# A change to a kernel

A Trainium2 kernel in Tile. Each change is traced through the code before it is run; then its result is given, and at the end why.

## The inputs

From the reference program:

~~~python
D_MODEL = 1024
BATCH = 1
SEQ = 1024
DEPTH = 2
MLA_HEADS = 8
QK_NOPE_DIM = 128
QK_ROPE_DIM = 64
V_HEAD_DIM = 128
Q_LORA_RANK = 384
KV_LORA_RANK = 256
ROPE_THETA = 10000.0
Q_BLOCK = 128
FOURIER_GROUPS = 4
FOURIER_GROUP_DIM = 128
FOURIER_WIDTH = FOURIER_GROUPS * FOURIER_GROUP_DIM
EVEN_IN_WIDTH = Q_LORA_RANK + KV_LORA_RANK + QK_ROPE_DIM + FOURIER_WIDTH
EVEN_MIX_WIDTH = MLA_HEADS * V_HEAD_DIM + FOURIER_WIDTH
SGU_CHUNK = 128
SGU_GROUPS = 8
SGU_WIDTH = 2 * D_MODEL
SGU_GROUP_DIM = SGU_WIDTH // SGU_GROUPS
D_FF = ((8 * D_MODEL + 3 * 256 - 1) // (3 * 256)) * 256
N_EVEN = (DEPTH + 1) // 2
N_ODD = DEPTH // 2
DN_ALPHA = (2 * DEPTH) ** 0.25
DN_BETA = (8 * DEPTH) ** -0.25
LN_EPS = 1e-5
RMS_EPS = 1e-6
kernel_name = "hybrid_mla_fnet_sgu_deepnorm_encoder"
_drawn_inputs = setup_inputs
def setup_inputs(seed: int = 0) -> dict:
    key = jax.random.key(seed)
    ks = jax.random.split(key, 24)
    def nrm(k, shape, scale):
        return jax.random.normal(k, shape, jnp.float32) * scale
    def gain(k, shape):
        return 1.0 + 0.02 * jax.random.normal(k, shape, jnp.float32)
    def small(k, shape):
        return 0.02 * jax.random.normal(k, shape, jnp.float32)
    E, O, L = N_EVEN, N_ODD, DEPTH
    return {
        "x": jax.random.normal(ks[0], (BATCH, SEQ, D_MODEL), jnp.float32),
        "even_w_in": nrm(ks[1], (E, D_MODEL, EVEN_IN_WIDTH), D_MODEL ** -0.5),
        "even_q_norm": gain(ks[2], (E, Q_LORA_RANK)),
        "even_w_uq": nrm(ks[3], (E, Q_LORA_RANK, MLA_HEADS * (QK_NOPE_DIM + QK_ROPE_DIM)), Q_LORA_RANK ** -0.5),
        "even_kv_norm": gain(ks[4], (E, KV_LORA_RANK)),
        "even_w_uk": nrm(ks[5], (E, KV_LORA_RANK, MLA_HEADS * QK_NOPE_DIM), KV_LORA_RANK ** -0.5),
        "even_w_uv": nrm(ks[6], (E, KV_LORA_RANK, MLA_HEADS * V_HEAD_DIM), KV_LORA_RANK ** -0.5 * DN_BETA),
        "even_w_out": nrm(ks[7], (E, EVEN_MIX_WIDTH, D_MODEL), EVEN_MIX_WIDTH ** -0.5 * DN_BETA),
        "odd_w_in": nrm(ks[8], (O, D_MODEL, 2 * SGU_WIDTH), D_MODEL ** -0.5),
        "odd_sgu_norm_g": gain(ks[9], (O, SGU_WIDTH)),
        "odd_sgu_norm_b": small(ks[10], (O, SGU_WIDTH)),
        "odd_w_spatial": nrm(ks[11], (O, SGU_GROUPS, SGU_CHUNK, SGU_CHUNK), SGU_CHUNK ** -0.5),
        "odd_b_spatial": gain(ks[12], (O, SGU_GROUPS, SGU_CHUNK)),
        "odd_w_out": nrm(ks[13], (O, SGU_WIDTH, D_MODEL), SGU_WIDTH ** -0.5 * DN_BETA),
        "mix_ln_g": gain(ks[14], (L, D_MODEL)),
        "mix_ln_b": small(ks[15], (L, D_MODEL)),
        "ffn_w_gate": nrm(ks[16], (L, D_MODEL, D_FF), D_MODEL ** -0.5),
        "ffn_w_up": nrm(ks[17], (L, D_MODEL, D_FF), D_MODEL ** -0.5 * DN_BETA),
        "ffn_w_down": nrm(ks[18], (L, D_FF, D_MODEL), D_FF ** -0.5 * DN_BETA),
        "ffn_ln_g": gain(ks[19], (L, D_MODEL)),
        "ffn_ln_b": small(ks[20], (L, D_MODEL)),
    }
def setup_inputs(seed=0):
    import zlib
    import numpy as np
    out = dict(_drawn_inputs(seed))
    spreads = {}
    factors = {'even_q_norm': 8.0,
     'even_w_uq': 5.425,
     'even_kv_norm': 8.0,
     'even_w_uk': 5.743,
     'even_w_uv': 4.923,
     'odd_sgu_norm_g': 8.0,
     'odd_sgu_norm_b': 8.0,
     'odd_b_spatial': 8.0}
    for name, (base, spread) in spreads.items():
        noise = np.random.default_rng([zlib.crc32(name.encode()), seed]).standard_normal(out[name].shape)
        drawn = base * np.exp(spread * noise) if base else spread * noise
        out[name] = __import__('jax').numpy.asarray(drawn.astype(out[name].dtype))
    for name, factor in factors.items():
        out[name] = (out[name] * factor).astype(out[name].dtype)
    return out
~~~

## The kernel

This version passes the check below. Parts that the changes do not touch are left out, as marked.

~~~python
import math
from contextlib import ExitStack
import numpy as np
import concourse.bass as bass
import concourse.tile as tile
from concourse import mybir
from concourse.masks import make_identity
F32 = mybir.dt.float32
F32R = mybir.dt.float32r
AF = mybir.ActivationFunctionType
ALU = mybir.AluOpType
AX = mybir.AxisListType
P = 128
D = 1024
S = 1024
NT = S // P
HEADS = 8
QL = 384
KVL = 256
NOPE = 128
ROPE = 64
FG = 4
FD = 128
DFF = 2816
SGU = 2048
ALPHA = 4.0 ** 0.25
LN_EPS = 1e-5
RMS_EPS = 1e-6
QUICK = 6
LAG = 3
SCALE = (NOPE + ROPE) ** -0.5
# ... lines 32 to 60 left out
    def cols(w, width=P, kn=8):
        k, n = w.shape
        w = w.reshape(k // (kn * P), kn, P, n // width, width).transpose(3, 0, 2, 1, 4)
        return c(w.reshape(-1, P, kn * width))
# ... lines 65 to 99 left out
class Trunk:
    def __init__(self, tc, aps, out, dump=None, upto=99):
        self.tc, self.nc, self.a, self.out = tc, tc.nc, aps, out
        self.dump, self.upto = dump or {}, upto
        self.uid = 0
    def name(self, s):
        self.uid += 1
        return f"{s}{self.uid}"
    def pool(self, name, side, bufs=1):
        return self.tc.tile_pool(name=self.name(name), bufs=bufs, side=side, reuse_waits="tile")
    def sub(self, out, a, b):
        self.nc.vector.tensor_tensor(out, a, b, op=ALU.subtract)
    def split(self, hi, lo, src, eng=None):
        self.nc.scalar.copy(hi, src)
        (eng or self.nc.vector).tensor_tensor(lo, src, hi.bitcast(F32), op=ALU.subtract)
    def mm3(self, ps, l, r, start, stop):
        (lh, ll), (rh, rl) = l, r
        mm = self.nc.tensor.matmul
        mm(ps, lh, rh, start=start, stop=False)
        mm(ps, lh, rl, start=False, stop=False)
        mm(ps, ll, rh, start=False, stop=stop)
    def mm_bank(self, shape=(P, 512)):
        return self.ps.tile(list(shape), F32, tag="mm", name=self.name("mm"), bufs=4)
    def s_bank(self, shape=(P, 2, 512)):
        return self.ps.tile(list(shape), F32, tag="S", name=self.name("S"), bufs=2)
    def raw(self, src):
        nraw, _, width = self.wbufs
        r = self.wp.tile([P, width], F32, tag="raw", name=self.name("raw"), bufs=nraw)
        r = r[:, :src.shape[1]]
        self.last_x = self.nc.sync.dma_start(r, src).ins
        return r
    def unit(self, src, kn=None, eng=None):
        r = self.raw(src)
        n = src.shape[1]
        hi, lo = (t[:, :n] for t in self.wpair())
        self.split(hi, lo, r, eng)
        if kn is None:
            return hi, lo
        return tuple(t.rearrange("p (k c) -> p k c", k=kn) for t in (hi, lo))
    def open_weights(self, es, raw, split, width=1024):
        self.wp = es.enter_context(self.pool("wts", "left"))
        self.wbufs = raw, split, width
        self.wcycle, self.wcount = [(self.wp, split)], 0
    def more_weights(self, es, side, n):
        b = (self.wp, self.wbufs[1])
        x = (es.enter_context(self.pool("wtx", side)), n)
        self.wcycle, self.wcount = ([b, b, x] if n == 2 else [b, b, b, b, x]), 0
    def less_weights(self):
        self.wcycle, self.wcount = self.wcycle[:1], 0
    def wpair(self):
        pool, bufs = self.wcycle[self.wcount % len(self.wcycle)]
        self.wcount += 1
        return tuple(pool.tile([P, 1024], F32R, tag=t, name=self.name(t), bufs=bufs) for t in ("whi", "wlo"))
    def to_xT(self, src, t, xT, small=False):
        nc = self.nc
        hi, lo = xT[t // 4]
        c = slice((t % 4) * P, (t % 4 + 1) * P)
        n = 4 if small else 8
        for k0 in range(0, 8, n):
            ps = self.mm_bank((P, 4, P)) if small else self.s_bank((P, 8, P))
            for k in range(n):
                nc.tensor.transpose(ps[:, k, :], src[:, (k0 + k) * P:(k0 + k + 1) * P], self.ident)
            self.split(hi[:, k0:k0 + n, c], lo[:, k0:k0 + n, c], ps)
    def xT_tiles(self, pool):
        return [tuple(pool.tile([P, 8, 512], F32R, tag=f"x{h}{b}", name=self.name("xT")) for h in "hl") for b in range(2)]
    def projT(self, ps, u, xT, tb, off=0, kn=8, width=P):
        hi, lo = u
        xh, xl = xT[tb]
        for k in range(kn):
            c = slice(off, off + width)
            self.mm3(ps, (hi[:, k, c], lo[:, k, c]), (xh[:, k, :], xl[:, k, :]), k == 0, k == kn - 1)
    def dstep(self, pages, units, first, end=None):
        nc = self.nc
        n = len(pages)
        for t in range(NT):
            for c in range(2):
                ps = self.mm_bank()
                tc_, cc = slice(t * P, (t + 1) * P), slice(c * 512, (c + 1) * 512)
                for i, ((ph, pl), (wh, wl)) in enumerate(zip(pages, units)):
                    self.mm3(ps, (ph[:, tc_], pl[:, tc_]), (wh[:, cc], wl[:, cc]), i == 0, i == n - 1)
                if first:
                    nc.vector.scalar_tensor_tensor(self.acc[t][:, cc], self.acc[t][:, cc], ALPHA, ps, ALU.mult, ALU.add)
                else:
                    nc.vector.tensor_tensor(self.acc[t][:, cc], self.acc[t][:, cc], ps, op=ALU.add)
            if end is None:
                continue
            gb, xT, store, ahead = end
            self.ln_tile(self.acc[t], gb, t, xT is None)
            if store is not None:
                store(t)
            if t == 3 and ahead is not None:
                self.ahead = ahead()
            if xT is not None and t >= LAG:
                self.to_xT(self.acc[t - LAG], t - LAG, xT)
        if end is not None and end[1] is not None:
            self.pending = [lambda t=t: self.to_xT(self.acc[t], t, end[1], True) for t in range(NT - LAG, NT)]
    def pend(self):
        if self.pending:
            self.pending.pop(0)()
    def load_gb(self, pool, layer, i):
        g, b = self.a["ln_g"][layer, i], self.a["ln_b"][layer, i]
        gt = pool.tile([P, D], F32, tag="g", name=self.name("g"))
        bt = pool.tile([P, D], F32, tag="b", name=self.name("b"))
        self.nc.sync.dma_start(gt, g.partition_broadcast(P))
        self.nc.sync.dma_start(bt, b.partition_broadcast(P))
        return gt, bt
    def rstd_of(self, out, var, eps, mul=None):
        nc = self.nc
        n = out.shape[1]
        if mul is None:
            nc.vector.tensor_scalar(out, var, eps, None, op0=ALU.add)
        else:
            nc.vector.tensor_scalar(out, var, mul, eps, op0=ALU.mult, op1=ALU.add)
        nc.gpsimd.tensor_tensor(out, out, self.mhalf[:, :n], op=ALU.pow)
    def ln_tile(self, x, gb, t, final):
        nc = self.nc
        st = self.small.tile([P, 2, 6], F32, tag="st", name=self.name("st"))
        mv = self.small.tile([P, 2], F32, tag="mv", name=self.name("mv"))
        rs = self.small.tile([P, 1], F32, tag="rs", name=self.name("rs"))
# ... lines 219 to 222 left out
        if final or t >= QUICK:
            n = 512 if final and t == NT - 1 else D
            for c in range(0, D, n):
                c = slice(c, c + n)
                nc.vector.scalar_tensor_tensor(x[:, c], x[:, c], mv[:, 0:1], gb[0][:, c], ALU.subtract, ALU.mult)
                nc.vector.scalar_tensor_tensor(x[:, c], x[:, c], rs, gb[1][:, c], ALU.mult, ALU.add)
                if final:
                    nc.sync.dma_start(self.out[0, t * P:(t + 1) * P, c], x[:, c])
            return
        nm = self.small.tile([P, 1], F32, tag="lm", name=self.name("lm"))
        nc.vector.tensor_scalar(nm, mv[:, 0:1], rs, -1.0, op0=ALU.mult, op1=ALU.mult)
        nc.scalar.activation(x, x, AF.Identity, bias=nm, scale=rs)
        nc.vector.tensor_tensor(x, x, gb[0], op=ALU.mult)
        nc.gpsimd.tensor_tensor(x, x, gb[1], op=ALU.add)
    def run(self):
        tc, nc, a = self.tc, self.nc, self.a
        with ExitStack() as top:
            self.ps = top.enter_context(tc.tile_pool(name="psum", bufs=2, space=bass.MemoryType.PSUM))
            dr = top.enter_context(tc.tile_pool(name="dram", bufs=1, space=bass.MemoryType.DRAM))
            cp = top.enter_context(self.pool("const", "left"))
            self.small = top.enter_context(self.pool("small", "left", bufs=4))
            self.ident = cp.tile([P, P], F32, name="ident")
            make_identity(nc, self.ident)
            self.ones = cp.tile([P, P], F32, name="ones")
            nc.vector.memset(self.ones, 1.0)
            nc.scalar.copy(self.small.tile([P, 1], F32, tag="nm", name="warm"), self.ones[:, 0:1])
            self.mhalf = cp.tile([P, 8], F32, name="mhalf")
            nc.vector.memset(self.mhalf, -0.5)
            mix = [dr.tile([P, S], F32, name=f"mix{i}") for i in range(12)]
            xs = [dr.tile([P, D], F32, name=f"xs{i}") for i in range(NT)]
            self.pending, self.ahead = [], None
            self.even_front(mix)
            if self.upto <= 1:
                return
            self.open_weights(top, 3, 4)
            self.open_weights(top, 3, 4)
            with ExitStack() as e1:
                xp = e1.enter_context(self.pool("xT1", "right"))
                late = ExitStack()
                with ExitStack() as e2:
                    self.more_weights(e2, "left", 2)
                    self.mlp_pools(e2, "left", late, "right")
                    xT = self.out_proj(mix, xp)
                    xT2 = self.xT_tiles(xp)
                    store = lambda t: nc.gpsimd.dma_start(xs[t], self.acc[t])
                    self.ffn(0, xT, xT2, store, lambda: [self.unit(a["o_v"][i], 4, nc.gpsimd) for i in range(2)])
                self.less_weights()
                vt = self.pool("vt", "left")
                tpages = self.odd_front(xT2, vt.__enter__(), late)
            with ExitStack() as e2:
                self.more_weights(e2, "right", 1)
                self.mlp_pools(e2, "right", e2, "right")
                for t in range(NT):
                    nc.gpsimd.dma_start(self.acc[t], xs[t])
                self.odd_out(tpages, vt)
                self.ffn(1, self.xT3, None, None, None)
                self.xp3.__exit__(None, None, None)
    def dump_tiles(self, name, tiles):
        if name in self.dump:
            for i, t in enumerate(tiles):
                self.nc.sync.dma_start(self.dump[name][i * P:(i + 1) * P, :], t)
    def mlp_pools(self, es, side, late, late_side):
        self.hp = es.enter_context(self.pool("h", side, bufs=4))
        ap = es.enter_context(self.pool("acc", side))
        lp = late.enter_context(self.pool("acl", late_side))
        self.acc = [(ap if t < NT - LAG else lp).tile([P, D], F32, name=self.name("acc")) for t in range(NT)]
        self.gbp = es.enter_context(self.pool("gb", side))
        self.tp = es.enter_context(self.pool("mt", side, bufs=2))
    def hpair(self):
        return tuple(self.hp.tile([P, S], F32R, tag=t, name=self.name(t)) for t in ("hhi", "hlo"))
    def even_front(self, mix):
        nc, a = self.nc, self.a
        col = lambda i: self.unit(a["w_in"][i], 8)
        with ExitStack() as keep:
            self.open_weights(keep, 3, 3)
            cn = keep.enter_context(self.pool("cn", "left"))
            rc = cn.tile([P, S], F32, name="rope_c")
            rs = cn.tile([P, S], F32, name="rope_s")
            pair = lambda n: (cn.tile([P, S], F32R, name=n + "h"), cn.tile([P, S], F32R, name=n + "l"))
            cq = [pair(f"cq{i}") for i in range(3)]
            ckv = [pair(f"ckv{i}") for i in range(2)]
            kr = pair("kr")
            gq = cn.tile([P, 3], F32, name="gq")
            gkv = cn.tile([P, 2], F32, name="gkv")
            with ExitStack() as fs:
                fp = fs.enter_context(self.pool("fefo", "left"))
                fe = [fp.tile([P, 512], F32, name=f"fe{i}") for i in range(FG)]
                fo = [fp.tile([P, 512], F32, name=f"fo{i}") for i in range(FG)]
                f512 = fp.tile([P, FG], F32, name="f512")
                chan = fp.tile([P, 2, 66], F32, name="chan")
                with ExitStack() as es:
                    xp = es.enter_context(self.pool("xT0", "right"))
                    xT = self.xT_tiles(xp)
                    rp = es.enter_context(self.pool("craw", "right"))
                    craw = lambda: rp.tile([P, S], F32, tag="craw", name=self.name("craw"), bufs=3)
                    def load_x(tb, kc):
                        r = self.raw(a["xT"][tb, kc]) if tb else craw()
                        if tb == 0:
                            nc.sync.dma_start(r, a["xT"][tb, kc])
                        r = r.rearrange("p (k c) -> p k c", k=2)
                        hi, lo = xT[tb]
                        k = slice(kc * 2, kc * 2 + 2)
                        self.split(hi[:, k, :], lo[:, k, :], r)
                    first = [self.wpair()]
                    r0 = self.wp.tile([P, 1024], F32, tag="raw", name=self.name("raw"), bufs=3)
                    r1 = self.wp.tile([P, 1024], F32, tag="raw", name=self.name("raw"), bufs=3)
                    for h in range(2):
                        c = slice(h * 512, h * 512 + 512)
                        nc.sync.dma_start(r0[:, c], a["w_in"][0][:, c])
                        nc.sync.dma_start(r1[:, c], a["xT"][0, 0][:, c])
# ... lines 333 to 335 left out
                    load_x(0, 1)
                    first.append(col(1))
                    load_x(0, 2)
                    load_x(0, 3)
                    first.append(col(2))
                    nc.gpsimd.dma_start(gq, a["g_q"])
                    nc.gpsimd.dma_start(gkv, a["g_kv"])
                    nc.vector.tensor_scalar(gq, gq, SCALE, None, op0=ALU.mult)
                    kvr = [craw(), craw()]
                    for tb in range(2):
                        c = slice(tb * 512, (tb + 1) * 512)
                        pss = [self.mm_bank() for _ in first]
                        for k in range(8):
                            if tb == 1 and k % 2 == 0:
                                load_x(1, k // 2)
                            xh, xl = xT[tb]
                            for ps, (hi, lo) in zip(pss, first):
                                self.mm3(ps, (hi[:, k, :], lo[:, k, :]), (xh[:, k, :], xl[:, k, :]), k == 0, k == 7)
                        for i in range(2):
                            nc.scalar.copy(kvr[i][:, c], pss[i])
                        if tb == 0:
                            kr0 = self.rotate_a(rp, pss[2])
                            continue
                        with self.tc.issue_after(self.last_x):
                            nc.sync.dma_start(rc, a["t_rope_c"])
                            nc.sync.dma_start(rs, a["t_rope_s"])
                            nc.sync.dma_start(chan, a["t_chan"].rearrange("p (b c) -> p b c", b=2))
                        c0 = slice(0, 512)
                        rr = self.rotate_b(kr0, rc[:, c0], rs[:, c0])
                        self.split(kr[0][:, c0], kr[1][:, c0], rr)
                        rr = self.rotate(rp, pss[2], rc[:, c], rs[:, c])
                        self.split(kr[0][:, c], kr[1][:, c], rr)
                    def fold(g):
                        u = col(6 + g)
                        up = rp.tile([P, 512], F32, tag="fr", name=self.name("fr"), bufs=2)
                        ps0, ps1 = self.mm_bank(), self.mm_bank()
                        self.projT(ps0, u, xT, 0)
                        self.projT(ps1, u, xT, 1)
                        nc.scalar.copy(up, ps1)
                        rev = up[:, 511:0:-1]
                        nc.vector.tensor_tensor(fe[g][:, 1:512], ps0[:, 1:512], rev, op=ALU.add)
                        nc.vector.tensor_tensor(fo[g][:, 1:512], ps0[:, 1:512], rev, op=ALU.subtract)
                        nc.vector.tensor_copy(fe[g][:, 0:1], ps0[:, 0:1])
                        nc.vector.memset(fo[g][:, 0:1], 0.0)
                        nc.vector.tensor_copy(f512[:, g:g + 1], up[:, 0:1])
                    qr = []
                    def q_latent(i):
                        u = col(3 + i)
                        qr.append(craw())
                        for tb in range(2):
                            ps = self.mm_bank()
                            self.projT(ps, u, xT, tb)
                            nc.scalar.copy(qr[i][:, tb * 512:(tb + 1) * 512], ps)
                    kv = self.rms(kvr, gkv, ckv, rp)
                    next(kv)
                    fold(0)
                    next(kv)
                    q_latent(0)
                    next(kv)
                    q_latent(1)
                    q_latent(2)
                    qn = self.rms(qr, gq, cq, rp)
                    next(qn)
                    fold(1)
                    next(qn)
                    fold(2)
                    next(qn)
                    fold(3)
                self.fourier(fe, fo, f512, chan, mix)
            self.attention(cq, ckv, kr, rc, rs, mix)
    def rotate_a(self, pool, ps):
        nc = self.nc
        t = pool.tile([P, 512], F32, tag="rt", name=self.name("rt"))
        w = pool.tile([P, 512], F32, tag="rw", name=self.name("rw"))
        nc.scalar.copy(t, ps)
        for b in range(4):
            nc.sync.dma_start(w[b * 32:(b + 1) * 32, :], t[(b ^ 1) * 32:((b ^ 1) + 1) * 32, :])
        return t, w
    def rotate_b(self, tw, c, s):
        nc = self.nc
        t, w = tw
        nc.gpsimd.tensor_tensor(t, t, c, op=ALU.mult)
        nc.gpsimd.tensor_tensor(w, w, s, op=ALU.mult)
        nc.vector.tensor_tensor(t, t, w, op=ALU.add)
        return t
    def rotate(self, pool, ps, c, s):
        return self.rotate_b(self.rotate_a(pool, ps), c, s)
    def rms(self, craw, gain, dst, rp):
        nc, n = self.nc, len(craw)
        sq = [rp.tile([P, S], F32, tag="sq", name=self.name("sq"), bufs=2) for i in range(2)]
        for i in range(n):
            nc.scalar.square(sq[min(i, 1)], craw[i])
            if i > 0:
                nc.gpsimd.tensor_tensor(sq[0], sq[0], sq[1], op=ALU.add)
        yield
        ms = self.mm_bank((P, NT, 2))
        for t in range(NT):
            nc.tensor.matmul(ms[:, t, :], sq[0][:, t * P:(t + 1) * P], self.ones[:, :2], start=True, stop=True)
        msb = self.small.tile([P, NT], F32, tag="ms", name=self.name("msb"))
        self.rstd_of(msb, ms[:, :, 0], RMS_EPS, mul=1.0 / (n * P))
        dgs = [rp.tile([P, 4, P], F32, tag=t, name=self.name("dg")) for t in ("rt", "rw")]
        for t in range(NT):
            nc.vector.tensor_scalar(dgs[t // 4][:, t % 4, :], self.ident, msb[:, t:t + 1], None, op0=ALU.mult)
        yield
        for tb in range(2):
            c = slice(tb * 512, (tb + 1) * 512)
            ps = self.mm_bank()
            nc.tensor.matmul(ps, self.ones, dgs[tb].rearrange("p t c -> p (t c)"), start=True, stop=True)
            for i in range(n):
                nc.vector.scalar_tensor_tensor(craw[i][:, c], craw[i][:, c], gain[:, i:i + 1], ps, ALU.mult, ALU.mult)
                self.split(dst[i][0][:, c], dst[i][1][:, c], craw[i][:, c])
        yield
    def fourier(self, fe, fo, f512, chan, mix):
        nc, a = self.nc, self.a
        H = FD // 2
        with ExitStack() as es:
            gp = es.enter_context(self.pool("gf", "right"))
            T = lambda shape, dt, name: gp.tile(shape, dt, name=self.name(name))
# ... lines 454 to 458 left out
            one = T([1, 2], F32R, "one")
            nc.gpsimd.dma_start(alt_f, a["t_alt"])
            nc.gpsimd.dma_start(altc_f, a["t_altc"])
            nc.vector.tensor_copy(alt, alt_f)
            nc.vector.tensor_copy(altc, altc_f)
            nc.vector.tensor_copy(one, self.ones[0:1, 0:2])
            gst, gstm = pair([1, FG * H], "gst"), pair([1, FG], "gstm")
            for k, src in ((0, fe), (1, fo)):
# ... lines 467 to 523 left out
            for i in range(2):
                for j in range(2):
                    y = gp.tile([P, S], F32, tag="yT", name=self.name("yT"), bufs=3)
# ... lines 527 to 529 left out
                    nc.vector.tensor_copy(y[:, 512:513], pc[:, i, 0:1])
                    page = mix[8 + 2 * i + j]
                    if j == 0:
                        nc.sync.dma_start(page, y)
                    else:
                        for x in range(2):
                            nc.sync.dma_start(page[x * H + 1:(x + 1) * H, :], y[x * H + 1:(x + 1) * H, :])
                            nc.sync.dma_start(page[x * H:x * H + 1, :], ym[2 * i + x:2 * i + x + 1, :])
    def attention(self, cq, ckv, kr, rc, rs, mix):
        nc, a = self.nc, self.a
        with ExitStack() as es:
            ap = es.enter_context(self.pool("attn", "right"))
            T = lambda shape, dt, tag, bufs=1: ap.tile(shape, dt, tag=tag, name=self.name(tag), bufs=bufs)
            st = {}
            def weights(hp):
                st[hp] = {"ur": self.unit(a["w_uqr"][hp], 3), "un": self.unit(a["w_uqn"][hp], 3), "ukv": self.unit(a["w_ukv"][hp], 2)}
            def up(ps, u, n, c, src, tb):
                s = slice(tb * 512, (tb + 1) * 512)
                for k in range(n):
                    self.mm3(ps, (u[0][:, k, c], u[1][:, k, c]), (src[k][0][:, s], src[k][1][:, s]), k == 0, k == n - 1)
            def rope(hp, tb):
                d = st[hp]
                if tb == 0:
                    d["qs"] = [T([P, S], F32R, "qs", 3) for h in range(2)]
                s = slice(tb * 512, (tb + 1) * 512)
                ps = self.mm_bank()
                up(ps, d["ur"], 3, slice(0, P), cq, tb)
                d["rot"] = self.rotate_a(ap, ps)
            def rope2(hp, tb):
                d = st[hp]
                s = slice(tb * 512, (tb + 1) * 512)
                rr = self.rotate_b(d["rot"], rc[:, s], rs[:, s])
                lo = T([P, 512], F32R, "rl")
                for h in range(2):
                    p = slice(h * 64, (h + 1) * 64)
                    qs = d["qs"][h]
                    self.split(qs[p, s], lo[p, :], rr[p, :])
                    o = slice((1 - h) * 64, (2 - h) * 64)
                    nc.sync.dma_start(qs.bitcast(F32)[o, s], lo.bitcast(F32)[p, :])
            def qk(hp, h, which, tb):
                d = st[hp]
                if tb == 0:
                    d[which, h] = tuple(T([P, S], F32R, f"{which}{x}{h}") for x in "hl")
                s = slice(tb * 512, (tb + 1) * 512)
                c = slice(h * P, (h + 1) * P)
                ps = self.mm_bank()
                if which == "q":
                    up(ps, d["un"], 3, c, cq, tb)
                else:
                    up(ps, d["ukv"], 2, c, ckv, tb)
                self.split(d[which, h][0][:, s], d[which, h][1][:, s], ps)
            def val(hp, t2):
                d = st[hp]
                if t2 == 0:
                    d["v"] = [tuple(T([P, NT, P], F32R, f"v{x}", 3) for x in "hl") for h in range(2)]
                ps = self.mm_bank((P, 2, 256))
                u = d["ukv"]
                for i in range(2):
                    s = slice((t2 * 2 + i) * P, (t2 * 2 + i + 1) * P)
                    for k in range(2):
                        self.mm3(ps[:, i, :], (ckv[k][0][:, s], ckv[k][1][:, s]), (u[0][:, k, 256:512], u[1][:, k, 256:512]), k == 0, k == 1)
                for h in range(2):
                    vh, vl = d["v"][h]
                    tt = slice(t2 * 2, t2 * 2 + 2)
                    self.split(vh[:, tt, :], vl[:, tt, :], ps[:, :, h * P:(h + 1) * P])
            def scores(hp, h, qt):
                d = st[hp]
                s = slice(qt * P, (qt + 1) * P)
                sc = self.s_bank()
                q, kk, qs = d["q", h], d["k", h], d["qs"][h]
                passes = [(q[0], kk[0]), (q[0], kk[1]), (q[1], kk[0]), (qs, kr[0]), (qs, kr[1])]
                for kb in range(2):
                    for i, (l, r) in enumerate(passes):
                        nc.tensor.matmul(sc[:, kb, :], l[:, s], r[:, kb * 512:(kb + 1) * 512], start=i == 0, stop=i == 4)
                nm = self.small.tile([P, 1], F32, tag="nm", name=self.name("nm"))
                den = self.small.tile([P, 1], F32, tag="den", name=self.name("den"))
                nc.vector.tensor_reduce(nm, sc, axis=AX.XY, op=ALU.max, negate=True)
                p = T([P, S], F32, "p", 2)
                nc.scalar.activation(p, sc.rearrange("p a b -> p (a b)"), AF.Exp, bias=nm, accum_out=den)
                nc.vector.reciprocal(den, den)
                nc.vector.tensor_scalar(p, p, den, None, op0=ALU.mult)
                d["p", h, qt] = p
            def turn(hp, h, qt):
                d = st[hp]
                if qt % 2 == 0:
                    d["pt"] = [tuple(T([P, 4, 256], F32R, f"pt{x}", 3) for x in "hl") for half in range(2)]
                p, pt = d.pop(("p", h, qt)), d["pt"]
                for half in range(2):
                    ps = self.mm_bank((P, 4, P))
                    for k in range(4):
                        kt = half * 4 + k
                        nc.tensor.transpose(ps[:, k, :], p[:, kt * P:(kt + 1) * P], self.ident)
                    o = slice((qt % 2) * P, (qt % 2 + 1) * P)
                    self.split(pt[half][0][:, :, o], pt[half][1][:, :, o], ps)
                if qt % 2 == 1:
                    d["ptr", h, qt // 2] = pt
            def pv(hp, h, qb):
                d = st[hp]
                if qb % 2 == 0:
                    d["page", h] = T([P, 512], F32, "page")
                page, pt = d["page", h], d.pop(("ptr", h, qb))
                ps = self.mm_bank((P, 256))
                vh, vl = d["v"][h]
                for kt in range(NT):
                    ph, pl = (t[:, kt % 4, :] for t in pt[kt // 4])
                    self.mm3(ps, (vh[:, kt, :], vl[:, kt, :]), (ph, pl), kt == 0, kt == NT - 1)
                nc.scalar.copy(page[:, (qb % 2) * 256:(qb % 2 + 1) * 256], ps)
                if qb % 2 == 1:
                    nc.gpsimd.dma_start(mix[hp * 2 + h][:, (qb // 2) * 512:(qb // 2 + 1) * 512], page)
            def front(hp):
                qks = [lambda tb=tb, w=w: qk(hp, 0, w, tb) for w in "qk" for tb in range(2)]
                return [lambda: rope(hp, 0), qks[0], lambda: rope2(hp, 0), lambda: rope(hp, 1), qks[1], lambda: rope2(hp, 1), qks[2], qks[3]] + [lambda t=t: val(hp, t) for t in range(4)]
            def back(hp):
                return [lambda tb=tb, w=w: qk(hp, 1, w, tb) for w in "qk" for tb in range(2)]
            items = [(hp, h, qt) for hp in range(HEADS // 2) for h in range(2) for qt in range(NT)]
            weights(0)
            for f in front(0):
                f()
            side = []
            for i in range(len(items) + 3):
                if i < len(items):
                    hp, h, qt = items[i]
                    if qt == 0 and h == 0:
                        side += back(hp)
                    if qt == 0 and h == 1 and hp + 1 < HEADS // 2:
                        weights(hp + 1)
                        side += front(hp + 1)
                    scores(hp, h, qt)
                    left = max(1, NT - 1 - qt)
                    for _ in range(-(-len(side) // left)):
                        side.pop(0)()
                if 1 <= i <= len(items):
                    turn(*items[i - 1])
                if i >= 3 and (i - 3) % 2 == 1:
                    hp, h, qt = items[i - 3]
                    pv(hp, h, qt // 2)
        self.dump_dram("mix", mix)
    def dump_dram(self, name, tiles):
        if name in self.dump:
            for i, t in enumerate(tiles):
                self.nc.sync.dma_start(self.dump[name][i * P:(i + 1) * P, :], t)
    def out_proj(self, mix, xp):
        nc, a = self.nc, self.a
        for t in range(NT):
            nc.gpsimd.dma_start(self.acc[t], a["x"][t * P:(t + 1) * P, :])
        gb = self.load_gb(self.gbp, 0, 0)
        xT = self.xT_tiles(xp)
        order = [8, 9, 10, 11, 0, 1, 2, 3, 4, 5, 6, 7]
        groups = [order[i:i + 2] for i in range(0, 8, 2)] + [order[8:]]
        for gi, ks in enumerate(groups):
            pages, units = [], []
            for k in ks:
                units.append(self.unit(a["w_out"][k]))
                r = self.raw(mix[k])
                h = self.hpair()
                self.split(h[0], h[1], r)
                pages.append(h)
            end = (gb, xT, None, lambda: self.first_units(0, 2)) if gi == len(groups) - 1 else None
            self.dstep(pages, units, gi == 0, end)
        self.dump_tiles("x0", self.acc)
        return xT
    def first_units(self, layer, n):
        return [self.unit(self.a[w][layer, 0], 8, self.nc.gpsimd) for w in ("w_gate", "w_up")[:n]]
    def ffn(self, layer, xT, xT_next, store, ahead):
        nc, a = self.nc, self.a
        wg, wu, wd = a["w_gate"][layer], a["w_up"][layer], a["w_down"][layer]
        gb = self.load_gb(self.gbp, layer, 1)
        pages = {}
        def gate_up(js):
            us = []
            for j in js:
                pages[j] = self.hpair()
                for w in (wg, wu):
                    if self.ahead:
                        us.append(self.ahead.pop(0))
                    else:
                        us.append(self.unit(w[j], 8, nc.gpsimd if self.pending else None))
            for tb in range(2):
                for i, j in enumerate(js):
                    ps = self.s_bank()
                    self.projT(ps[:, 0, :], us[2 * i], xT, tb)
                    self.pend()
                    self.projT(ps[:, 1, :], us[2 * i + 1], xT, tb)
                    self.pend()
                    c = slice(tb * 512, (tb + 1) * 512)
                    sg = self.tp.tile([P, 512], F32, tag="sg", name=self.name("sg"))
                    nc.scalar.activation(sg, ps[:, 0, :], AF.Silu)
                    nc.vector.tensor_tensor(sg, sg, ps[:, 1, :], op=ALU.mult)
                    self.split(pages[j][0][:, c], pages[j][1][:, c], sg)
        nj = DFF // P
        groups = [(j, j + 1) for j in range(0, nj - 4, 2)] + [tuple(range(nj - 4, nj))]
        gate_up((0, 1))
        done = 2
        for gi, js in enumerate(groups):
            while done < min(nj, js[-1] + 2):
                gate_up((done,))
                done += 1
            units = [self.unit(wd[j]) for j in js]
            end = (gb, xT_next, store, ahead) if gi == len(groups) - 1 else None
            self.dstep([pages[j] for j in js], units, gi == 0, end)
    def odd_front(self, xT, vp, late):
        nc, a = self.nc, self.a
        with ExitStack() as es:
            sp = es.enter_context(self.pool("stat", "left"))
            T = lambda shape, dt, tag, bufs=1: sp.tile(shape, dt, tag=tag, name=self.name(tag), bufs=bufs)
            V = lambda: vp.tile([P, 2048], F32, tag="vt", name=self.name("vt"), bufs=9)
            st = T([P, NT, 8, 6], F32, "st")
            vs, units = [], {}
            def v_tiles(g, ts):
                if g not in units:
                    units[g] = self.ahead or [self.unit(a["o_v"][g * 2 + i], 4, nc.gpsimd if g == 1 else None) for i in range(2)]
                    self.ahead = None
                    vs.append(V().rearrange("p (n c) -> p n c", n=NT))
                for t in ts:
                    ps = self.mm_bank((P, 256))
                    xh, xl = xT[t // 4]
                    s = slice((t % 4) * P, (t % 4 + 1) * P)
                    for k in range(8):
                        wh, wl = units[g][k // 4]
                        self.mm3(ps, (xh[:, k, s], xl[:, k, s]), (wh[:, k % 4, :], wl[:, k % 4, :]), k == 0, k == 7)
                    nc.scalar.activation(vs[g][:, t, :], ps, AF.Gelu)
# ... lines 751 to 764 left out
            T = lambda shape, dt, tag, bufs=1: op.tile(shape, dt, tag=tag, name=self.name(tag), bufs=bufs)
# ... lines 766 to 804 left out
        groups = [(j, j + 1) for j in range(0, 12, 2)] + [(12, 13, 14, 15)]
        for gi, js in enumerate(groups):
# ... lines 807 to 819 left out
def trunk(tc, aps, out, dump=None, upto=99):
    Trunk(tc, aps, out, dump, upto).run()
def kernel(**inputs):
    import concourse.bacc as bacc
    from concourse.bass_utils import run_bass_kernel_spmd
    nc = bacc.Bacc("TRN2", target_bir_lowering=False, num_devices=1)
    arrays = {**layouts(inputs), **tables()}
    aps = {n: nc.dram_tensor(n, v.shape, mybir.dt.from_np(v.dtype), kind="ExternalInput").ap() for n, v in arrays.items()}
    out = nc.dram_tensor("out", (1, S, D), F32, kind="ExternalOutput").ap()
    with tile.TileContext(nc) as tc:
        trunk(tc, aps, out)
    r = run_bass_kernel_spmd(nc, [arrays], core_ids=[0])
    return r.results[0]["out"]
~~~

## The check

Each version is built for the chip and then run in the instruction-level simulator with its race detector on. The run must end, and the outputs must be finite and agree with the reference within bounds. A version can fail by a data race, a semaphore race, a deadlock, NaN or inf, wrong values, a read of memory that it has not written, or a refusal by the build. The simulator fills memory that was never written with NaN and refuses most reads of bytes that still belong to an earlier tile. Tile gives a tile its slot at its first write; tiles of one tag take their slots in the order in which the code first writes them, while other ready work may be reordered; a deadlock over slots is found when the kernel is built. The race detector takes semaphore waits and drains, with what follows from them, as order. Queue order serves between TensorE's matmuls and transposes, except in the row-tile case below; on another engine it does not order a compute instruction's write after an earlier compute instruction's read, whatever the distance. It also counts as data races, when nothing orders them, two engines on one PSUM bank and 32-partition quadrant, reads included; two matmuls from different row tiles of one tiling mode into one bank and quadrant; and two Pool instructions in which different Q7 cores both read or both write the same 16 partitions, the cores being counted from each operand's start partition. A wait on an engine's compute instruction covers its earlier compute instructions. Most reads of SBUF or PSUM bytes last written under another tensor's name are refused, padding included.

## Change 1, to the kernel above

~~~diff
--- before.py
+++ after.py
@@ -240,6 +240,7 @@
             self.ps = top.enter_context(tc.tile_pool(name="psum", bufs=2, space=bass.MemoryType.PSUM))
             dr = top.enter_context(tc.tile_pool(name="dram", bufs=1, space=bass.MemoryType.DRAM))
             cp = top.enter_context(self.pool("const", "left"))
+            self.open_weights(top, 3, 4)
             self.small = top.enter_context(self.pool("small", "left", bufs=4))
             self.ident = cp.tile([P, P], F32, name="ident")
             make_identity(nc, self.ident)
@@ -254,7 +255,6 @@
             self.even_front(mix)
             if self.upto <= 1:
                 return
-            self.open_weights(top, 3, 4)
             self.open_weights(top, 3, 4)
             with ExitStack() as e1:
                 xp = e1.enter_context(self.pool("xT1", "right"))
@@ -294,7 +294,6 @@
         nc, a = self.nc, self.a
         col = lambda i: self.unit(a["w_in"][i], 8)
         with ExitStack() as keep:
-            self.open_weights(keep, 3, 3)
             cn = keep.enter_context(self.pool("cn", "left"))
             rc = cn.tile([P, S], F32, name="rope_c")
             rs = cn.tile([P, S], F32, name="rope_s")
@@ -365,11 +364,13 @@
                         self.split(kr[0][:, c0], kr[1][:, c0], rr)
                         rr = self.rotate(rp, pss[2], rc[:, c], rs[:, c])
                         self.split(kr[0][:, c], kr[1][:, c], rr)
-                    def fold(g):
+                    def fold(g, between=None):
                         u = col(6 + g)
                         up = rp.tile([P, 512], F32, tag="fr", name=self.name("fr"), bufs=2)
                         ps0, ps1 = self.mm_bank(), self.mm_bank()
                         self.projT(ps0, u, xT, 0)
+                        if between is not None:
+                            next(between)
                         self.projT(ps1, u, xT, 1)
                         nc.scalar.copy(up, ps1)
                         rev = up[:, 511:0:-1]
@@ -388,7 +389,7 @@
                             nc.scalar.copy(qr[i][:, tb * 512:(tb + 1) * 512], ps)
                     kv = self.rms(kvr, gkv, ckv, rp)
                     next(kv)
-                    fold(0)
+                    fold(0, kv)
                     next(kv)
                     q_latent(0)
                     next(kv)
@@ -396,7 +397,7 @@
                     q_latent(2)
                     qn = self.rms(qr, gq, cq, rp)
                     next(qn)
-                    fold(1)
+                    fold(1, qn)
                     next(qn)
                     fold(2)
                     next(qn)
@@ -414,7 +415,7 @@
     def rotate_b(self, tw, c, s):
         nc = self.nc
         t, w = tw
-        nc.gpsimd.tensor_tensor(t, t, c, op=ALU.mult)
+        nc.vector.tensor_tensor(t, t, c, op=ALU.mult)
         nc.gpsimd.tensor_tensor(w, w, s, op=ALU.mult)
         nc.vector.tensor_tensor(t, t, w, op=ALU.add)
         return t
@@ -422,15 +423,17 @@
         return self.rotate_b(self.rotate_a(pool, ps), c, s)
     def rms(self, craw, gain, dst, rp):
         nc, n = self.nc, len(craw)
-        sq = [rp.tile([P, S], F32, tag="sq", name=self.name("sq"), bufs=2) for i in range(2)]
-        for i in range(n):
-            nc.scalar.square(sq[min(i, 1)], craw[i])
-            if i > 0:
-                nc.gpsimd.tensor_tensor(sq[0], sq[0], sq[1], op=ALU.add)
-        yield
         ms = self.mm_bank((P, NT, 2))
-        for t in range(NT):
-            nc.tensor.matmul(ms[:, t, :], sq[0][:, t * P:(t + 1) * P], self.ones[:, :2], start=True, stop=True)
+        for tb in range(2):
+            c = slice(tb * 512, (tb + 1) * 512)
+            sq = [rp.tile([P, 512], F32, tag=t, name=self.name("sq")) for t in ("rt", "rw")]
+            for i in range(n):
+                nc.scalar.square(sq[min(i, 1)], craw[i][:, c])
+                if i > 0:
+                    nc.vector.tensor_tensor(sq[0], sq[0], sq[1], op=ALU.add)
+            yield
+            for t in range(4):
+                nc.tensor.matmul(ms[:, tb * 4 + t, :], sq[0][:, t * P:(t + 1) * P], self.ones[:, :2], start=True, stop=True)
         msb = self.small.tile([P, NT], F32, tag="ms", name=self.name("msb"))
         self.rstd_of(msb, ms[:, :, 0], RMS_EPS, mul=1.0 / (n * P))
         dgs = [rp.tile([P, 4, P], F32, tag=t, name=self.name("dg")) for t in ("rt", "rw")]
@@ -559,13 +562,13 @@
                 d = st[hp]
                 s = slice(tb * 512, (tb + 1) * 512)
                 rr = self.rotate_b(d["rot"], rc[:, s], rs[:, s])
-                lo = T([P, 512], F32R, "rl")
+                lo = d["rot"][1]
                 for h in range(2):
                     p = slice(h * 64, (h + 1) * 64)
                     qs = d["qs"][h]
                     self.split(qs[p, s], lo[p, :], rr[p, :])
                     o = slice((1 - h) * 64, (2 - h) * 64)
-                    nc.sync.dma_start(qs.bitcast(F32)[o, s], lo.bitcast(F32)[p, :])
+                    nc.sync.dma_start(qs.bitcast(F32)[o, s], lo[p, :])
             def qk(hp, h, which, tb):
                 d = st[hp]
                 if tb == 0:
@@ -625,17 +628,14 @@
                     d["ptr", h, qt // 2] = pt
             def pv(hp, h, qb):
                 d = st[hp]
-                if qb % 2 == 0:
-                    d["page", h] = T([P, 512], F32, "page")
-                page, pt = d["page", h], d.pop(("ptr", h, qb))
+                page, pt = T([P, 256], F32, "page"), d.pop(("ptr", h, qb))
                 ps = self.mm_bank((P, 256))
                 vh, vl = d["v"][h]
                 for kt in range(NT):
                     ph, pl = (t[:, kt % 4, :] for t in pt[kt // 4])
                     self.mm3(ps, (vh[:, kt, :], vl[:, kt, :]), (ph, pl), kt == 0, kt == NT - 1)
-                nc.scalar.copy(page[:, (qb % 2) * 256:(qb % 2 + 1) * 256], ps)
-                if qb % 2 == 1:
-                    nc.gpsimd.dma_start(mix[hp * 2 + h][:, (qb // 2) * 512:(qb // 2 + 1) * 512], page)
+                nc.scalar.copy(page, ps)
+                nc.sync.dma_start(mix[hp * 2 + h][:, qb * 256:(qb + 1) * 256], page)
             def front(hp):
                 qks = [lambda tb=tb, w=w: qk(hp, 0, w, tb) for w in "qk" for tb in range(2)]
                 return [lambda: rope(hp, 0), qks[0], lambda: rope2(hp, 0), lambda: rope(hp, 1), qks[1], lambda: rope2(hp, 1), qks[2], qks[3]] + [lambda t=t: val(hp, t) for t in range(4)]
@@ -647,6 +647,8 @@
                 f()
             side = []
             for i in range(len(items) + 3):
+                if i == len(items) - 5:
+                    self.ahead = [(self.unit(a["w_out"][k]), self.unit(mix[k])) for k in (8, 9)]
                 if i < len(items):
                     hp, h, qt = items[i]
                     if qt == 0 and h == 0:
@@ -679,6 +681,11 @@
         for gi, ks in enumerate(groups):
             pages, units = [], []
             for k in ks:
+                if self.ahead:
+                    u, h = self.ahead.pop(0)
+                    units.append(u)
+                    pages.append(h)
+                    continue
                 units.append(self.unit(a["w_out"][k]))
                 r = self.raw(mix[k])
                 h = self.hpair()
~~~

### Trace

1. The diff, in order.
 - `run`: `self.open_weights(top, 3, 4)` is added before `self.small`. One of the two calls after `even_front` is removed and one stays.
 - `even_front`: `self.open_weights(keep, 3, 3)` is removed.
 - `fold(g, between=None)`: can advance a generator between its projections, on banks of tag "mm". `fold(0, kv)` and `fold(1, qn)` use it.
 - `rotate_b`: the multiply by `c` moves from Pool to Vector.
 - `rms`: two half passes with `sq` as [P, 512] under tags "rt"/"rw", the add on Vector, one more yield.
 - `rope2`: `lo` becomes `d["rot"][1]`, and tag "rl" goes.
 - `pv`: `page` is [P, 256], stored each time on the sync queue.
 - `attention`: at `i == len(items) - 5` it fills `self.ahead` with units for k = 8, 9.
 - `out_proj`: takes those pairs out of `self.ahead`.

2. Generator counts. `rms` now yields after the squares of tb=0, after the squares of tb=1, after `dgs`, and at the end: four. `kv` receives `next(kv)`, one inside `fold(0, kv)`, one after it, one after `q_latent(0)`: four. `qn` receives one, one in `fold(1, qn)`, one after it, one after `fold(2)`: four. No StopIteration arises, and every `dst` half is written before `fourier` and `attention`.

3. Can the half passes mix up their squares? Trip tb=0, n=2: `sq[0]` = square of columns 0:512 of `craw[0]`, `sq[1]` that of `craw[1]`, Vector adds, and matmuls t=0..3 write `ms[:, 0..3, :]`. Trip tb=1 makes new tiles under "rt"/"rw"; their first writes wait for the release of the old ones, whose last readers are those matmuls, issued earlier. It then fills `ms[:, 4..7, :]`. For n=3, i=2 rewrites `sq[1]` after the add of i=1 has read it, an order that Tile's tracking supplies on the tile. The divisor 1/(n*P) is unchanged. Each matmul there is complete by itself with `start=True, stop=True`, and no partial sum in `ms` stays open for another start to break.

4. Banks. In `fold(0, kv)`, the first writes go `ps0`, `ms`, `ps1`: three live "mm" banks of four. `q_latent(0)` takes more after `ms` has been read by `rstd_of`. No circular wait.

5. `rotate_b` on Vector: two SBUF inputs from partition 0, fp32 out to SBUF, legal. The Pool multiply writes only `w`, and the Vector add reads it through a tracked dependency.

6. `rope2`: is `w` still needed when `lo` overwrites it? The add `tensor_tensor(t, t, w)` has consumed it, and `rr` is `t`. `split` writes `lo[p, :]` from `rr[p, :]` minus `hi`. For h=0 that is partitions 0:64, for h=1 64:128, and each DMA reads just those. The next `rotate_a` gets a new "rw" slot only after the DMAs release this one. The closing fact is that all readers belong to the same tile.

7. `pv`: qb = 0, 1, 2, 3 store columns 0:256, 256:512, 512:768, 768:1024 of `mix[hp*2+h]`, the whole page. The single slot waits for the DMA that reads it. Later `raw(mix[k])` reads are tracked on the DRAM tile.

8. `self.ahead` in attention: 64 items, so i=59, i.e. hp=3, h=1, qt=3. `unit(a["w_out"][8])`, `unit(mix[8])` and the pair for 9 take four pairs of the four. The holders are "ur", "un", "ukv" of hp=3; `back(3)` was emptied during h=0 by qt=6, and `front(3)` ran before. Pages 8 and 9 come from `fourier`, ahead of attention. `out_proj` pops two pairs at gi=0 and then the list is empty. No wait is circular here.

9. Space in attention, near the limit, in bytes per partition. const 512 + 512 + 32 = 1,056; `small` about 1,024 for its printed tags; weights 3 × 4,096 + 8 × 4,096 = 45,056; `cn` 8,192 + 24,576 + 16,384 + 8,192 + 64 = 57,408. The right pool: qs 12,288, q/k 32,768, v 24,576, p 8,192, pt 24,576, page 1,024, rt+rw 4,096 = 107,520. The sum is about 212,064. The Trainium skill puts the usable part at about 208 KiB, 212,992. It fits narrowly, which explains the smaller `page` and the dropped "rl".

10. The weight pools after `even_front`. Before the change, of two `open_weights(top, 3, 4)` calls only the second pool received tiles, since `self.wp` was replaced at once. An empty pool needs no bytes. Now the first call comes before `even_front`, whose `unit` and `raw` calls put "raw", "whi" and "wlo" tiles in it: 45,056 bytes. It was entered on `top`, so it closes only when `run` ends. The remaining call opens a second pool, also on `top`, and `out_proj` from k = 10, plus `ffn`, fills it with three raw and four split pairs: another 45,056.

11. Is there room for both in the first MLP section? Bytes per partition:
 - const and small: about 2,080
 - first weights: 45,056
 - second weights: 45,056
 - "xT1": four tiles of 8 × 512 × 4 = 65,536, with xT and xT2 sharing tags
 - "wtx", n=2: 2 × 2 × 4,096 = 16,384
 - "h": 2 × 4 × 4,096 = 32,768
 - "acc" 5 × 4,096 and "acl" 3 × 4,096: 32,768
 - "gb": 8,192
 - "mt": 2 × 2,048 = 4,096

 The total is about 251,900. With one filled pool it is about 206,900, which fits the 212,992 and agrees with the passing kernel. With two it exceeds even the 229,376 physical bytes.

12. Can anything release the first pool? `less_weights` and `more_weights` alter `wcycle` and close no pool. The pairs in `self.ahead` live in the first pool and are used in `out_proj`. No printed line exits it, and a tag's slots belong to its pool while it is open. The omitted lines of `even_front` and `attention` lie before this section and hold no name for the stack `top`.

13. Weighing. The schedule, generator and DMA changes close in steps 2 to 8. The leftover second `open_weights(top, 3, 4)` exceeds SBUF by about 39 KB on every schedule, and it is met at allocation, before any instruction runs. The forecast is a refusal by the build for lack of space.

Verdict before the run: the build refuses it (chance of passing: 4 in 100).

### Result

The version was refused by the build.

~~~text
ValueError: Not enough space for pool "acc911" with 20 kb per partition, max_allocated=0 in MemoryType.SB. There was 5.8125 kb per partition left
  Pool allocated at kernel.py:286
  line 837, in kernel: trunk(tc, aps, out)
  line 828, in trunk: Trunk(tc, aps, out, dump, upto).run()
  line 239, in run: with ExitStack() as top:
~~~

## Trying a fix

Steps 10 and 11 found this: "acc911" is the five-tile "acc" pool, 20 kb; the second filled "wts" pool, 44 kb, leaves 5.8125 kb. The patch drops that second `open_weights`. It also mends a slip in `out_proj`: popped pairs no longer advance `wcount`.

~~~diff
--- before.py
+++ after.py
@@ -256,5 +256,4 @@
             if self.upto <= 1:
                 return
-            self.open_weights(top, 3, 4)
             with ExitStack() as e1:
                 xp = e1.enter_context(self.pool("xT1", "right"))
@@ -684,4 +683,5 @@
                 if self.ahead:
                     u, h = self.ahead.pop(0)
+                    self.wcount += 1
                     units.append(u)
                     pages.append(h)
~~~

With 49.8 kb left, "acc", "acl", "gb" and "mt" need 44. `more_weights` resets `wcount`; ten `out_proj` units and 66 in `ffn` would put the second "o_v" unit at index 77, in "wtx", which closes before `odd_front` reads it. Counting the two popped pairs restores 78 and 79, both in "wts". Remaining risks are the narrow space in attention, likely accepted since the build got past it, and the left-out Fourier lines. Chance of passing: 82 in 100.

The patched version passed the check.

The patched version passed, which confirms that one filled "wts" pool leaves room for the MLP pools; it was not run on a chip. The patch cures the fault for the check and gives up no part of the change. The line `self.wcount += 1` was not tested alone, so the run does not prove that it was needed. The space doubt about attention and the left-out Fourier lines is settled for this version.

## Why change 1 failed

Pools that are open together must fit in SBUF together, as the message states and as the Trainium skill's SBUF page bounds. Before the change, the pool of `even_front` closed with `keep`, and the first of the two calls `self.open_weights(top, 3, 4)` was replaced before any tile was made, so only one filled "wts" pool stood beside the MLP pools.

On a chip. The build refuses this version, so no program exists and nothing reaches a chip.

The trace in hindsight. The forecast was right. Steps 10 and 11 decided it: two filled weight pools on `top`, then a sum of 251,936 bytes against 206,880 with one pool. Step 12 held that nothing closes the first pool. The excess of about 39 KB in step 13 counts the whole section; the build stopped at "acc" already, short by 14.1875 KiB. The pass of the patched version supports step 9, that the attention section fits, and steps 2 to 8 on the schedule changes. The trace did not follow `wcount` through the pairs that `out_proj` no longer makes, so step 13's closing of the schedule changes was incomplete; the try followed it. Step 3 names the matmuls as the last readers of both old tiles; the old `sq[1]` is last read by the Vector add, and the new tile's first write waits for that release all the same. Step 12 places left-out lines in `attention`, which is printed whole; they are in `even_front` and `fourier`, and the finding does not rest on them.

To carry over. When a change moves a pool's opening to a longer-lived stack and makes earlier code use it, look for a leftover opening that used to be harmless because its twin stayed empty, and add up every pool open together at the fullest section.
